# A change to a kernel

A Trainium2 kernel in raw Bass. Each change is traced through the code before it is run; then its result is given, and at the end why.

## The inputs

From the reference program:

~~~python
D_MODEL = 1024
BATCH = 1
SEQ = 256
DEPTH = 1
HEAD_DIM = 64
D_MIX = D_MODEL
N_HEADS_A = (D_MIX // 2) // HEAD_DIM
N_KV_A = 2
N_HEADS_B = (D_MIX // 2) // HEAD_DIM
DILATED_CONFIGS = ((128, 1), (512, 4), (2048, 16))
Q_BLOCK = 128
GRID_W = 64
ROPE_THETA = 10000.0
D_FF = 2816
EPS = 1e-6
NEG_INF = -1e30
A_Q = N_HEADS_A * HEAD_DIM
A_KV = N_KV_A * HEAD_DIM
B_QKV = N_HEADS_B * HEAD_DIM
QKV_COLS = A_Q + 2 * A_KV + 3 * B_QKV
QKV_SPLITS = (A_Q, A_Q + A_KV, A_Q + 2 * A_KV, A_Q + 2 * A_KV + B_QKV, A_Q + 2 * A_KV + 2 * B_QKV)
DEPTH_2 = 2
RG_WIDTH = 512
RG_HEADS = 8
RG_HEAD_DIM = RG_WIDTH // RG_HEADS
RG_CONV = 4
RG_C = 8.0
SB_HEADS = 8
SB_HEAD_DIM = 64
SB_WIDTH = SB_HEADS * SB_HEAD_DIM
SB_QBLOCK = 128
AB_IN = 2 * RG_WIDTH + 3 * SB_WIDTH
AB_MIX = RG_WIDTH + SB_WIDTH
S5_WIDTH = 512
S5_GROUP = 16
S5_GROUPS = S5_WIDTH // S5_GROUP
S5_STATE = 64
MOBA_HEADS = 4
MOBA_HEAD_DIM = 128
MOBA_WIDTH = MOBA_HEADS * MOBA_HEAD_DIM
MOBA_BLOCK = 256
MOBA_TOPK = 3
def setup_inputs(seed=0):
    out = dict(first_inputs(seed))
    for name, value in second_inputs(seed + 1).items():
        if name != "x":
            out[name + "_2"] = value
    return out
def setup_inputs(seed=0):
    import zlib
    import numpy as np
    out = dict(_drawn_inputs(seed))
    spreads = {}
    factors = {'ffn1_post_g': 3.761,
     'mix_post_g': 3.157,
     'q_norm_g': 5.809,
     'k_norm_g': 5.641,
     'ffn2_pre_g': 5.547,
     'ffn2_post_g': 7.597,
     'ab_norm_2': 8.0,
     'ab_conv_b_2': 4.82,
     'ab_gate_a_b_2': 29.134,
     'ab_gate_x_b_2': 24.065,
     'cd_norm_2': 124.736,
     'cd_lam_re_2': 64.0,
     'cd_lam_im_2': 37.76,
     'cd_log_dt_2': 45.064,
     'cd_b_re_2': 53.344,
     'cd_b_im_2': 51.032,
     'cd_c_re_2': 54.144,
     'cd_c_im_2': 52.552,
     'cd_glu_b_2': 200.0,
     'ffn_norm_2': 21.382,
     'final_norm_2': 192.588}
    for name, (base, spread) in spreads.items():
        noise = np.random.default_rng([zlib.crc32(name.encode()), seed]).standard_normal(out[name].shape)
        drawn = base * np.exp(spread * noise) if base else spread * noise
        out[name] = __import__('jax').numpy.asarray(drawn.astype(out[name].dtype))
    for name, factor in factors.items():
        out[name] = (out[name] * factor).astype(out[name].dtype)
    return out
~~~

## The kernel

This version passes the check below. Parts that the changes do not touch are left out, as marked.

~~~python
from contextlib import ExitStack
import math
import numpy as np
import concourse.bass as bass
from concourse import mybir
F32 = mybir.dt.float32
F32R = mybir.dt.float32r
ACT = mybir.ActivationFunctionType
ALU = mybir.AluOpType
AX = mybir.AxisListType
P = 128
SEQ = 256
TT = SEQ // P
D = 1024
KC = D // P
FF = 2816
FCH = FF // P
HD = 64
EPS = 1e-6
NEG = -1e30
GU = 2 * KC * P
# ... lines 22 to 32 left out
COL_GAIN = 0
# ... lines 34 to 39 left out
COL_GLUB = COL_DSKIP + 4
# ... lines 41 to 44 left out
COL_HALFPI = COL_SEL + 2
COL_EPS = COL_HALFPI + 1
N_COLS = COL_EPS + 2
# ... lines 48 to 54 stand in the diff
BOTH = (((2, 20),),) * 4
def both_at(f, i):
    return any(first <= i < end for first, end in BOTH[f])
def both_count(f, i):
    return sum(min(max((i if g == f else FCH) - first, 0), end - first) for g in range(f + 1) for first, end in BOTH[g])
ROPES = (2, 0, 1, 3, 5, 4, 6)
ROPE_AT = (0, 1, 2, 3, 4, 6, 7)
# ... lines 62 to 74 left out
FFN_ITEM = [part_base("ffn", n) for n in range(4)]
MIX_ITEM = [part_base("mix", n) for n in range(3)]
# ... lines 77 to 83 stand in the diff
class Step:
    def __init__(self, sem):
# ... lines 86 to 89 left out
    def done(self, engine):
        engine.wait_ge(self.sem, self.count)
def build(nc, a):
    with ExitStack() as ctx:
# ... lines 94 to 98 left out
        hT_both = sb("hT", [P, KC, 2, SEQ], F32R)
        hT = [hT_both[:, :, part, :] for part in range(2)]
        gu_raw = sb("gu_raw", [P, 2, GU])
        dn_raw = sb("dn_raw", [P, 2, D])
        gu = [sb("gu_" + part, [P, 2, GU], F32R) for part in ("high", "low")]
# ... lines 104 to 108 left out
        ident = sb("ident", [P, P])
# ... lines 110 to 119 left out
        ps = ctx.enter_context(nc.psum_tensor("ps", [P, 8 * 512], F32))
        def bank(i, n=1):
            return ps[:, i * 512:(i + n) * 512]
# ... lines 123 to 140 left out
        squares = scratch[:, 5632:5632 + 2048].rearrange("p (k n) -> p k n", k=4)
# ... lines 142 to 151 left out
        vA = take(TT * P).rearrange("p (t n) -> p t n", t=TT)
        vB = take(TT * 512).rearrange("p (t n) -> p t n", t=TT)
        raw = take(2 * 512).rearrange("p (r n) -> p r n", r=2)
# ... lines 155 to 171 left out
        after = at[0]
# ... lines 173 to 192 left out
        after = at[0]
# ... lines 194 to 197 left out
        st = {n: small[:, 160 + 2 * k:162 + 2 * k + 2 * (n in ("ss", "pss"))] for k, n in
# ... lines 199 to 204 left out
        s5p = {n: small[:, 182 + 16 * k:198 + 16 * k] for k, n in
               enumerate(["sin", "cos", "re1", "im1", "re2", "im2", "re3", "im3", "re4", "im4"])}
        def col(k, n=1):
            return cols[:, k:k + n]
# ... lines 209 to 214 stand in the diff
            "sq_done", "std_ready", "last_half", "half_high", "rinv_ready", "rB_psum", "rB_ready", "hT_psum", "hT_high", "hT_low",
            "gate_scaled", "gate_sum", "up_sum", "gate_rest", "up_rest", "gelu_done", "vfree",
# ... lines 217 to 223 stand in the diff
            "tables_ready", "exp_dt", "lam_e", "lam_den", "lam_rden", "lam_s", "s5_arg", "s5_trig", "s5_rden", "angles", "trig",
            "zeroed", "conv_done", "gates_done", "rg_act", "rg_q", "rg_sqrt", "rg_ix", "rg_y", "rg_high", "rg_done",
# ... lines 226 to 230 left out
        gu_loaded = [s["gu_loaded0"], s["gu_loaded1"]]
        dn_loaded = [s["dn_loaded0"], s["dn_loaded1"]]
        def loaded(item):
            return 16 * (item // 2 + 1)
# ... lines 235 to 238 left out
        PASSES = ((0, 0), (0, 1), (1, 0))
        def wait_used(engine, g):
            for f in range(4):
                if FFN_ITEM[f] <= g < FFN_ITEM[f] + FCH:
                    engine.wait_ge(s["up_ready"], FCH * f + g - FFN_ITEM[f] + 1)
            for m in range(3):
                if MIX_ITEM[m] <= g < MIX_ITEM[m] + MIX_IN[m] + MIX_OUT:
                    engine.wait_ge(s["proj_done"], UNITS[m] + g - MIX_ITEM[m] + 1)
        def wait_bank(engine, p, k):
            n = p // 2
            if p % 2 == 0:
                engine.wait_ge(*((s["ffn_bank"], 3 * n + k + 1) if k < 3 else (s["down_done"], FCH * (n + 1))))
            elif k < 2:
                engine.wait_ge(s["mix_t0"], 2 * n + k + 1)
# ... lines 253 to 264 stand in the diff
            elif m == 1:
                if j < 8:
                    engine.wait_ge(s["vfree"], j + 1)
                else:
                    engine.wait_ge(s["proj_free"], j - 5)
            elif j in (4, 7):
                engine.wait_ge(s["proj_free"], 5 if j == 4 else 6)
            else:
                engine.wait_ge(s["vfree"], 8 + (j + 1 if j < 4 else j))
        def rope_heads(r):
            return 2 if r == 2 else 4
# ... lines 276 to 287 left out
        def by_gate(buffer):
            return buffer[:, 0, :].rearrange("p (w n) -> p w n", w=2)
# ... lines 290 to 297 stand in the diff
            sp_.dma_start(ident[:, :], a["ident"]).then_inc(s["ident_loaded"], 16)
            first_item = a["wgu"][0].rearrange("p (w n) -> p w n", w=2)
            for h, arrived in enumerate(("first_loaded", "gu_loaded0")):
                hs = slice(h * 512, h * 512 + 512)
                sp_.dma_start(x[:, :, hs], a["x"][:, :, hs]).then_inc(s["x_loaded%d" % h], 16)
                sp_.dma_start(by_gate(gu_raw)[:, :, hs], first_item[:, :, hs]).then_inc(s[arrived], 16)
# ... lines 304 to 309 stand in the diff
                        u, c = first_out + (g - first_out) // 2 * 2, out_half(m, g - first_out) * 1024
                        sp_.dma_start(gu_raw[:, slot, :].rearrange("p (u n) -> p u n", u=2),
                                      a["wgu"][u:u + 2, :, c:c + 1024].rearrange("u p n -> p u n")) \
                           .then_inc(gu_loaded[slot], 16)
                        return
                sp_.dma_start(gu_raw[:, slot, :], a["wgu"][stored_at(g) if isinstance(g, int) else g]).then_inc(gu_loaded[slot], 16)
            def load_dn(d, slot, guard=True):
                if guard:
                    sp_.wait_ge(s["dn_split"], d - 1)
                sp_.dma_start(dn_raw[:, slot, :], a["wdn"][d]).then_inc(dn_loaded[slot], 16)
# ... lines 320 to 341 left out
            for name, value, t, half in (("final_act", 1, 0, 0), ("final_dve", 1, 1, 0), ("final_dve", 2, 1, 1)):
                hs = slice(half * 512, half * 512 + 512)
                sp_.wait_ge(s[name], value)
                sp_.dma_start(a["out"][:, t, hs], postw[:, t, hs]).then_inc(s["out_stored"], 16)
            sp_.wait_ge(s["out_stored"], 16 * 2 * TT)
        @block.tensor
        def _(pe):
            def transposes(n, t, h):
                for c in range(4 * h, 4 * h + 4):
                    if c % 4 == 0 and n == 0:
# ... lines 352 to 360 stand in the diff
                    nc.tensor.matmul(bank(b)[:, SEQ:SEQ + P], ident[:, :], ident[:, :], start=True, stop=True)
            def broadcast_rinv(k, b):
                pe.wait_ge(s["rinv_ready"], TT * (0, 2, 3, 4, 5, 6)[k] + TT)
                for t in range(TT):
                    i = nc.tensor.matmul(bank(b)[:, t * P:(t + 1) * P],
                                         st["rinv"][:, t:t + 1].broadcast_to([P, P]), ident[:, :],
# ... lines 367 to 373 stand in the diff
                else:
                    pe.wait_ge(s["gu_split"], item + 1)
                if not isinstance(G, int) or G >= 2:
                    pe.wait_ge(s["prod_done"], G - 1)
                for w in range(2):
                    if first == 0 and w == 1:
                        pe.wait_ge(s["gu_split"], item + 1)
# ... lines 381 to 469 left out
                down_end(G0 + FCH - 2)
            def project(m, v, feature, halves=range(2)):
# ... lines 472 to 478 stand in the diff
                        for pw_, px in PASSES:
                            wk = gu[pw_][:, sl, k * SEQ:(k + 1) * SEQ]
                            cut_ = slice(h * P, (h + 1) * P)
                            lhsT, rhs = ((wk[:, cut_], hT[px][:, k, :]) if feature
                                         else (hT[px][:, k, cut_], wk))
                            i = nc.tensor.matmul(unit_bank(v)[:, h * SEQ:(h + 1) * SEQ], lhsT, rhs,
                                                 start=(pw_, px, k) == (0, 0, 0),
                                                 stop=(pw_, px, k) == (1, 0, KC - 1))
                if h == 1:
                    i.then_inc(s["proj_done"], 1)
            def project_first(m, n, feature, after_three):
                item = MIX_ITEM[m]
                sl = item % 2
                pe.wait_ge(s["gu_split"], item + 1)
                for k in range(KC):
                    wait_hT(n, k)
                    if k == 3:
                        after_three()
                    for h in range(2):
                        for pw_, px in PASSES:
                            wk = gu[pw_][:, sl, k * SEQ:(k + 1) * SEQ]
                            cut_ = slice(h * P, (h + 1) * P)
                            lhsT, rhs = ((wk[:, cut_], hT[px][:, k, :]) if feature
                                         else (hT[px][:, k, cut_], wk))
                            i = nc.tensor.matmul(unit_bank(0)[:, h * SEQ:(h + 1) * SEQ], lhsT, rhs,
# ... lines 504 to 509 stand in the diff
            def rope_transposes(k):
                pe.wait_ge(s["rop_ready"], k + 1)
                if k:
                    pe.wait_ge(s["ropT_evac"], k)
                w = rope_heads(ROPES[k]) * HD
                for c in range(w // P):
                    for t in range(TT):
                        i = nc.tensor.transpose(bank(2)[:, c * SEQ + t * P:c * SEQ + (t + 1) * P],
                                                rop[:, k % 2, t * w + c * P:t * w + (c + 1) * P], ident[:, :])
                i.then_inc(s["ropT_psum"], 1)
# ... lines 520 to 604 left out
            pe.wait_ge(s["ident_loaded"], 16)
            for t in range(TT):
# ... lines 607 to 623 stand in the diff
            rope_transposes(3)
            pair_transposes(0)
            project(0, 6, False, (0,))
# ... lines 627 to 858 left out
        def _(act):
# ... lines 860 to 878 left out
            def gu_high(g):
                if g >= 2:
                    wait_used(act, g - 2)
                act.wait_ge(gu_loaded[g % 2], loaded(g))
                nc.scalar.activation(gu[0][:, g % 2, :], gu_raw[:, g % 2, :], ACT.Copy) \
                  .then_inc(s["gu_high"], 1)
            def gu_high_half(g, w):
                wait_used(act, g - 2)
                act.wait_ge(gu_loaded[g % 2], loaded(g))
# ... lines 888 to 893 stand in the diff
            def warm_sqrt():
                step.mark(nc.scalar.activation(st["warm"][:, 0:1], col(COL_HALFPI), ACT.Sqrt))
                step.done(act)
            def norm(n, tiles=range(TT)):
                for t in tiles:
                    if n == 0:
                        act.wait_ge(s["x_loaded%d" % t], 16)
                    else:
                        for half in range(2):
                            wait_x(act, n - 1, 2 * t + half)
                    nc.scalar.activation(postw[:, t, :], x[:, t, :], ACT.Square,
                                         accum_out=st["ss"][:, t:t + 1]).then_inc(s["sq_done"], 1)
                    act.wait_ge(s["sq_done"], TT * n + t + 1)
                    nc.scalar.activation(st["std"][:, t:t + 1], st["ss"][:, t:t + 1], ACT.Sqrt,
                                         scale=1.0 / D, bias=col(COL_EPS)).then_inc(s["std_ready"], 1)
            def norm_last():
# ... lines 910 to 914 left out
                nc.scalar.activation(st["std"][:, 0:1], st["ss"][:, 0:1], ACT.Sqrt,
                                     scale=1.0 / D, bias=col(COL_EPS)).then_inc(s["std_ready"], 1)
                wait_x(act, 6, 2)
                nc.scalar.activation(squares[:, 2, :], x[:, 1, 0:512], ACT.Square,
                                     accum_out=st["ss"][:, 2:3]).then_inc(s["sq_done"], 1)
                act.wait_ge(s["sq_done"], TT * N_NORM + 2)
                act.wait_ge(s["final_mean"], 1)
                nc.scalar.activation(st["std"][:, 1:2], st["ss"][:, 2:3], ACT.Sqrt,
                                     scale=1.0 / D, bias=st["mean0"][:, 0:1]).then_inc(s["std_ready"], 1)
                act.wait_ge(s["rinv_ready"], TT * N_NORM + 1)
                for k in range(2):
                    act.wait_ge(s["final_gain"], k + 1)
                    hs = slice(k * 512, k * 512 + 512)
                    nc.scalar.activation(postw[:, 0, hs], postw[:, 0, hs], ACT.Copy,
# ... lines 929 to 934 stand in the diff
                    nc.scalar.activation(hT[0][:, c, :], chunk(n, c), ACT.Copy, scale=col(COL_GAIN + n * KC + c)) \
                      .then_inc(s["hT_high"], 1)
            def ffn(f, side={}):
                base, G0 = FFN_ITEM[f], FCH * f
                def step_of(i, r=None, at=0):
                    both = both_at(f, at)
# ... lines 941 to 999 left out
            def evacuate(m, v, dst):
                act.wait_ge(s["proj_done"], UNITS[m] + v + 1)
                for t in range(TT):
                    i = nc.scalar.activation(dst[:, t, :], bank(v % 2)[:, t * SEQ:(t + 1) * SEQ], ACT.Copy,
                                             scale=st["rinv"][:, t:t + 1])
# ... lines 1005 to 1010 stand in the diff
                    act.wait_ge(s["gained"], 4 * p + t + 1)
# ... lines 1012 to 1018 stand in the diff
                t, first = k // 2, k % 2 == 0
# ... lines 1020 to 1026 stand in the diff
                    step.done(act)
                else:
                    nc.scalar.activation(st["pstd"][:, t:t + 1], st["pss"][:, k:k + 1], ACT.Sqrt, scale=1.0 / D,
                                         bias=st["pmean0"][:, t:t + 1]).then_inc(s["pstd_ready"], 1)
            def head_exps(m):
                act.wait_ge(s["max_ready"], PAIRS + m + 1)
                for t in range(TT):
                    to = probs[m][:, t * SEQ:(t + 1) * SEQ]
                    i = nc.scalar.activation(to, to, ACT.Exp, bias=stat[:, m, t:t + 1], scale=1.0,
                                             accum_out=stat[:, m, 2 + t:3 + t])
# ... lines 1037 to 1048 left out
            for k in range(4):
                if k == 2:
                    act.wait_ge(gu_loaded[0], loaded(0))
                ks = slice(k * 256, k * 256 + 256)
                nc.scalar.activation(by_gate(gu[0])[:, :, ks], by_gate(gu_raw)[:, :, ks], ACT.Copy) \
                  .then_inc(s["first_high" if k < 3 else "gu_high"], 1)
                norm_out(0, range(2 * k, 2 * k + 2))
            act.wait_ge(gu_loaded[1], loaded(1))
            for w, done in enumerate(("first_high", "gu_high")):
                nc.scalar.activation(gu[0][:, 1, w * 1024:w * 1024 + 1024], gu_raw[:, 1, w * 1024:w * 1024 + 1024],
                                     ACT.Copy).then_inc(s[done], 1)
            dn_high_first(0)
            norm(0)
            step.mark(nc.scalar.activation(st["warm"][:, 0:1], col(COL_HALFPI), ACT.Silu))
# ... lines 1063 to 1073 stand in the diff
                nc.scalar.activation(rope_dst(ROPES[k]), bank(2)[:, 0:n * SEQ]
                                     .rearrange("p (c q) -> p c q", q=SEQ), ACT.Copy) \
                  .then_inc(s["ropT_evac"], 1)
            def rope_raw(k):
                v, r = ROPE_AT[k], ROPES[k]
                if k >= 2:
                    act.wait_ge(s["rop_ready"], k - 1)
# ... lines 1081 to 1095 stand in the diff
                nc.scalar.activation(qk["std"][:, 0:nh], qk["var"][:, 0:nh], ACT.Sqrt).then_inc(s["qkstd_ready"], 1)
            def values_in(v):
                act.wait_ge(s["proj_done"], v + 1)
                c = 0 if v == 5 else SEQ
                for t in range(TT):
                    i = nc.scalar.activation(vB[:, t, c:c + SEQ], bank(v % 2)[:, t * SEQ:(t + 1) * SEQ], ACT.Copy,
                                             scale=st["rinv"][:, t:t + 1])
                i.then_inc(s["proj_free"], 1)
            def pair_exps(p):
# ... lines 1105 to 1107 left out
                for e in range(2):
                    for t in range(TT):
                        to = pair_probs[:, p % 2, 2 * SEQ * e + t * SEQ:2 * SEQ * e + (t + 1) * SEQ]
                        dense = p < PAIRS // 2
                        i = nc.scalar.activation(
                            to, bank(4 + e)[:, t * SEQ:(t + 1) * SEQ] if dense else to, ACT.Exp,
                            bias=pair_stat(p, 0)[:, e, t:t + 1], scale=HD ** -0.5 if dense else 1.0,
                            accum_out=pair_stat(p, 2)[:, e, t:t + 1])
                i.then_inc(s["p_ready"], 1)
            def pair_pT_out(p):
# ... lines 1118 to 1120 left out
                nc.scalar.activation(pair_pT[:, p % 2, :], bank(6, 2), ACT.Copy).then_inc(s["pt_ready"], 1)
            def pair_high(p):
                act.wait_ge(s["v_done"], p + 1)
# ... lines 1124 to 1138 stand in the diff
            next_high(4)
            rope_in_out(2)
# ... lines 1141 to 1223 left out
            def next_high(v):
                gu_high(MIX_ITEM[1] + v + 2)
# ... lines 1226 to 1373 left out
        def _(dve):
# ... lines 1375 to 1379 left out
            def gu_low_half(g, w):
# ... lines 1381 to 1383 left out
                if w == 1:
                    i.then_inc(s["gu_split"], 1)
# ... lines 1386 to 1388 left out
            def next_splits(f):
                dve.wait_ge(s["dn_high"], FCH * f + 1)
                nc.vector.tensor_tensor(dn[1][:, 0, :], dn_raw[:, 0, :], dn[0][:, 0, :], ALU.subtract) \
                  .then_inc(s["dn_split"], 1)
            def low_of(c, src, name, value, done, dst=hT):
# ... lines 1394 to 1407 stand in the diff
                    nc.vector.scalar_tensor_tensor(
                        hT[1][:, c, :], chunk(n, c),
                        col(COL_GAIN + n * KC + c), hT[0][:, c, :], ALU.mult, ALU.subtract) \
                      .then_inc(s["hT_low"], 1)
            def norm_final():
# ... lines 1413 to 1415 left out
                nc.vector.tensor_tensor_reduce(out=squares[:, 3, :], in0=x[:, 1, 512:], in1=x[:, 1, 512:], scale=1.0,
                                               scalar=0.0, op0=ALU.mult, op1=ALU.add,
                                               accum_out=st["ss"][:, 3:4]).then_inc(s["final_square"], 1)
# ... lines 1419 to 1428 left out
                    nc.vector.scalar_tensor_tensor(postw[:, 1, hs], x[:, 1, hs], st["rinv"][:, 1:2],
                                                   gpost[:, 1, hs], ALU.mult, ALU.mult).then_inc(s["final_dve"], 1)
# ... lines 1431 to 1512 left out
            def gained(p, k):
                t, hs = half_of(k)
                if p % 2:
                    i = nc.vector.tensor_tensor(postw[:, t, hs], bank(k), gpost[:, p % 2, hs], ALU.mult)
                else:
                    i = nc.vector.scalar_tensor_tensor(postw[:, t, hs], bank(k), st["rinv"][:, t:t + 1],
                                                       gpost[:, p % 2, hs], ALU.mult, ALU.mult)
                i.then_inc(s["gained"], 1)
            def row_factor(p, t):
                dve.wait_ge(s["pstd_ready"], TT * p + t + 1)
                step.mark(nc.vector.reciprocal(st["prinv"][:, t:t + 1], st["pstd"][:, t:t + 1]))
# ... lines 1524 to 1530 stand in the diff
                t, hs = half_of(k)
                wait_bank(dve, p, k)
                if p % 2:
                    i = nc.vector.tensor_tensor(x[:, t, hs], x[:, t, hs], bank(k), ALU.add)
                else:
# ... lines 1536 to 1543 stand in the diff
                row_factor(p, 0)
                normed_x(p, 0)
                gained(p, 1)
                row_factor(p, 1)
                normed_x(p, 2)
                normed_x(p, 1)
                norm_low(p + 1, range(2))
                gained(p, 3)
                norm_low(p + 1, range(2, 3))
                normed_x(p, 3)
                norm_low(p + 1, range(3, KC))
                norm_rows(p + 1)
# ... lines 1556 to 1576 left out
            for k in range(4):
                dve.wait_ge(*((s["first_high"], k + 1) if k < 3 else (s["gu_high"], 1)))
                ks = slice(k * 256, k * 256 + 256)
                nc.vector.tensor_tensor(by_gate(gu[1])[:, :, ks], by_gate(gu_raw)[:, :, ks], by_gate(gu[0])[:, :, ks],
                                        ALU.subtract).then_inc(s["first_low" if k < 3 else "gu_split"], 1)
# ... lines 1582 to 1584 left out
            dve.wait_ge(s["gu_high"], 2)
            gu_low_half(1, 1)
# ... lines 1587 to 1593 stand in the diff
                    nh = tab.shape[3]
                    for t in range(TT):
                        i = nc.vector.tensor_tensor(
                            tab[:, part, t, :, :],
# ... lines 1598 to 1603 stand in the diff
            dve.wait_ge(s["s5_arg"], 1)
            nc.vector.reciprocal(s5c[:, 2, :], chw[:, 4, :]).then_inc(s["s5_rden"], 1)
            def flat(tab):
                return tab.rearrange("p t h d -> p (t h d)")
            def rope_squares(k):
                w = TT * rope_heads(ROPES[k]) * HD
                src, sq = raw[:, k % 2, 0:w], kTB.rearrange("p c q -> p (c q)")[:, 0:w]
                dve.wait_ge(s["raw_ready"], k + 1)
                step.mark(nc.vector.tensor_tensor(sq, src, src, ALU.mult))
                step.done(dve)
                step.mark(nc.vector.tensor_reduce(qk["ss"][:, 0:w // HD], sq.rearrange("p (h d) -> p h d", d=HD),
                                                  AX.X, ALU.add))
                step.done(dve)
                nc.vector.tensor_scalar(qk["var"][:, 0:w // HD], qk["ss"][:, 0:w // HD], 1.0 / HD, EPS,
                                        ALU.mult, ALU.add).then_inc(s["qkvar_ready"], 1)
# ... lines 1619 to 1649 left out
            def next_low(v):
                gu_low(MIX_ITEM[0] + v + 2)
            def pair_max(p):
# ... lines 1653 to 1661 left out
                for e in range(2):
                    for t in range(TT):
                        f = 2 * SEQ * e + t * SEQ
                        step.mark(nc.vector.tensor_tensor_reduce(
                            out=pair_probs[:, p % 2, f:f + SEQ], in0=bank(4 + e)[:, t * SEQ:(t + 1) * SEQ],
                            in1=biasB[:, t, :], scale=HD ** -0.5, scalar=-3e38, op0=ALU.add, op1=ALU.max,
                            accum_out=top[:, e, t:t + 1]))
# ... lines 1669 to 1677 left out
            def pair_low(p):
                dve.wait_ge(s["o_high"], p + 1)
# ... lines 1680 to 1694 stand in the diff
            next_low(3)
            rope_sum(3)
# ... lines 1697 to 1729 left out
            pair_low(6)
            out_low(0, 0)
# ... lines 1732 to 1751 stand in the diff
            normed_x(1, 3)
            norm_low(2, range(4))
            dve.wait_ge(s["gu_high"], FFN_ITEM[1] + 2)
# ... lines 1755 to 1766 left out
            def next_low(v):
                gu_low(MIX_ITEM[1] + v + 2)
# ... lines 1769 to 2154 left out
    wgu = np.concatenate([
        ffn_gu(w["ffn1_w_gate"][0], w["ffn1_w_up"][0]),
        mix_gu([qa, qkv[:, 512:], wo]),
        ffn_gu(w["ffn2_w_gate"][0], w["ffn2_w_up"][0]),
        mix_gu([ab, w["ab_w_out_2"][0]]),
        ffn_gu(w["ffn_w_gate_2"][0], w["ffn_w_up_2"][0]),
# ... lines 2161 to 2245 left out
~~~

## The check

Each version is built for the chip and then run in the instruction-level simulator with its race detector on. The run must end, and the outputs must be finite and agree with the reference within bounds. A version can fail by a data race, a semaphore race, a deadlock, NaN or inf, wrong values, a read of memory that it has not written, or a refusal by the build. The simulator fills memory that was never written with NaN and refuses most reads of bytes that still belong to an earlier tile.

## Change 1, to the kernel above

~~~diff
--- before.py
+++ after.py
@@ -48,7 +48,7 @@
 MIX_IN = (9, 10, 8)
 MIX_OUT = 4
 PAIRS = 8
-ORDER0 = (2, 0, 1, 3, 5, 7, 4, 6, 8)
+ORDER0 = (None, None, None, None, 5, 7, 4, 6, 8)
 ORDER1 = (0, 1, 4, 6, 5, 7, 2, 3, 8, 9)
 ORDER2 = (0, 1, 2, 4, 6, 3, 5, 7)
 HEADS = 4
@@ -77,7 +77,7 @@
 N_ITEMS = FFN_ITEM[3] + FCH
 def stored_at(item):
     for m, order in enumerate((ORDER0, ORDER1, ORDER2)):
-        if 0 <= item - MIX_ITEM[m] < len(order):
+        if 0 <= item - MIX_ITEM[m] < len(order) and order[item - MIX_ITEM[m]] is not None:
             return MIX_ITEM[m] + order[item - MIX_ITEM[m]]
     return item
 UNITS = [sum(MIX_IN[:m]) + MIX_OUT * m for m in range(4)]
@@ -209,6 +209,7 @@
         def in_time(v):
             return v.rearrange("p (b s) -> p s b", b=S5_T)
         s = {n: sem(n) for n in [
+            "tile_psum", "tile_high", "tile_low", "pair_t0", "pair_half",
             "x_loaded0", "x_loaded1", "early_loaded", "s5c_loaded", "late_loaded", "ab_loaded", "cd_loaded",
             "biasM_loaded", "gu_loaded0", "gu_loaded1", "dn_loaded0", "dn_loaded1", "gpost_loaded", "gpost_ffn2", "gpost_final", "out_stored",
             "ident_loaded", "first_loaded", "first_high", "first_low", "filler_set",
@@ -217,7 +218,7 @@
             "gu_high", "gu_split", "dn_high", "dn_split",
             "gate_ready", "up_ready", "silu_ready", "prod_done", "act_high", "act_ready", "down_done",
             "ffn_bank", "mix_t0",
-            "psq_done", "pstd_ready", "gained", "x_ready", "final_square", "final_mean", "final_gain", "final_dve", "final_act",
+            "psq_done", "pstd_ready", "gained", "x_ready", "final_square", "final_mean", "post_mean", "final_gain", "final_dve", "final_act",
             "proj_done", "proj_free", "raw_ready", "qkvar_ready", "qkstd_ready", "xn_ready", "t2_ready",
             "rop_ready", "ropT_psum", "ropT_evac",
             "s_ready", "max_ready", "p_ready", "pn_ready", "pt_psum", "pt_ready", "v_done", "o_high", "o_ready",
@@ -253,12 +254,20 @@
             else:
                 engine.wait_ge(s["proj_done"], UNITS[n] + MIX_IN[n] + 2 if k == 2 else UNITS[n + 1])
         def wait_x(engine, p, k):
-            order = (0, 1, 2, 3) if p in (1, 6) else (0, 2, 1, 3)
+            order = (0, 1, 2, 3) if p in (0, 1, 6) else (0, 2, 1, 3)
             engine.wait_ge(s["x_ready"], 4 * p + order.index(k) + 1)
         def unit_bank(pos):
             return ps[:, 256:768] if pos == 0 else bank(3) if pos == 1 else bank(pos % 2)
+        def pair_of(pair, t):
+            return bank(2 + 4 * pair + t)
+        def tile_chunk(t, c):
+            return (bank(4 + c) if c < 4 else bank(c % 2)[:, c // 2 % 2 * P:])[:, 0:P]
+        def by_pair(buffer, slot):
+            return buffer[:, slot, :].rearrange("p (u n) -> p u n", u=2)
         def wait_unit(engine, m, j):
-            if m == 0 and j in ROPE_AT:
+            if m == 0 and j == "pair 0":
+                engine.wait_ge(s["raw_ready"], 2)
+            elif m == 0 and j in ROPE_AT:
                 engine.wait_ge(s["raw_ready"], ROPE_AT.index(j) + 1)
             elif m == 0:
                 engine.wait_ge(s["proj_free"], 1 if j == 5 else 2)
@@ -290,8 +299,10 @@
         def chunk(n, c):
             return ps[:, 512 * (4 + c % 4) + c // 4 * SEQ:][:, 0:SEQ] if n in (1, 3) else \
                 ps[:, 2048 + c * SEQ:2048 + (c + 1) * SEQ]
+        def hT_base(n):
+            return KC * (n - (n > 1))
         def chunk_done(n, c):
-            return KC * n + (c if n in (1, 3) else c // 2 * 2 + 1) + 1
+            return hT_base(n) + (c if n in (1, 3) else c // 2 * 2 + 1) + 1
         block = ctx.enter_context(nc.Block())
         @block.sync
         def _(sp_):
@@ -304,6 +315,12 @@
             def load_gu(g, slot, guard=True):
                 if guard:
                     sp_.wait_ge(s["gu_split"], g - 1)
+                if isinstance(g, int) and 0 <= g - MIX_ITEM[0] < 4:
+                    u, c = MIX_ITEM[0] + (g - MIX_ITEM[0]) // 2, (g - MIX_ITEM[0]) % 2 * 1024
+                    sp_.dma_start(by_pair(gu_raw, slot),
+                                  a["wgu"][u:u + 3:2, :, c:c + 1024].rearrange("u p n -> p u n")) \
+                       .then_inc(gu_loaded[slot], 16)
+                    return
                 for m in range(3):
                     first_out = MIX_ITEM[m] + MIX_IN[m]
                     if isinstance(g, int) and first_out <= g < first_out + MIX_OUT:
@@ -352,9 +369,11 @@
                         pe.wait_ge(s["x_loaded%d" % h], 16)
                     elif c % 4 == 0:
                         wait_x(pe, n - 1, 2 * t + h)
-                    i = nc.tensor.transpose(chunk(n, c)[:, t * P:(t + 1) * P], x[:, t, c * P:(c + 1) * P],
-                                            ident[:, :])
-                    if t == 1:
+                    to = tile_chunk(t, c) if n == 1 else chunk(n, c)[:, t * P:(t + 1) * P]
+                    i = nc.tensor.transpose(to, x[:, t, c * P:(c + 1) * P], ident[:, :])
+                    if n == 1:
+                        i.then_inc(s["tile_psum"], 1)
+                    elif t == 1:
                         i.then_inc(s["hT_psum"], 1)
             def fill(n, b):
                 for _ in range(n):
@@ -367,7 +386,7 @@
                                          start=True, stop=True)
                 i.then_inc(s["rB_psum"], 1)
             def wait_hT(n, k):
-                pe.wait_ge(s["hT_low"], KC * n + k + 1)
+                pe.wait_ge(s["hT_low"], hT_base(n) + k + 1)
             def gate_up(h, sl, item, G, both=False, first=None, between=None):
                 if first == 0:
                     pe.wait_ge(s["first_low"], 4)
@@ -472,7 +491,9 @@
                 item = MIX_ITEM[m] + v
                 sl = item % 2
                 pe.wait_ge(s["gu_split"], item + 1)
-                if v >= 2:
+                if (m, v) in ((0, 4), (0, 5)):
+                    wait_unit(pe, 0, "pair 0")
+                elif v >= 2:
                     wait_unit(pe, m, 0 if v < 4 else v - 2)
                 for h in halves:
                     for k in range(KC):
@@ -504,6 +525,24 @@
                                                  start=(pw_, px, k) == (0, 0, 0),
                                                  stop=(pw_, px, k) == (1, 0, KC - 1))
                 i.then_inc(s["proj_done"], 1)
+            def pair_unit(pair, q, t, ks, ready=None):
+                item = MIX_ITEM[0] + 2 * pair + q
+                for k in ks:
+                    if pair == 1 and t == 0 and q == 0 and k % 4 in (0, 2):
+                        pe.wait_ge(*((s["pair_half"], 1) if k == 0 else (s["gu_split"], item + 1)))
+                    elif k % 4 == 0:
+                        pe.wait_ge(s["gu_split"], item + 1)
+                    if ready is not None:
+                        pe.wait_ge(*ready(k))
+                    for pw_, px in PASSES:
+                        both = gu[pw_][:, item % 2, :].rearrange("p (u k n) -> p k u n", u=2, k=4)[:, k % 4]
+                        i = nc.tensor.matmul(pair_of(pair, t).rearrange("p (u n) -> p u n", u=2),
+                                             hT[px][:, k, t * P:(t + 1) * P], both,
+                                             start=(pw_, px, k) == (0, 0, 0), stop=(pw_, px, k) == (1, 0, KC - 1))
+                if t == 1:
+                    i.then_inc(s["proj_done"], 1)
+                elif ks[-1] == KC - 1:
+                    i.then_inc(s["pair_t0"], 1)
             def rest_of_x(n):
                 transposes(n, 0, 1)
                 transposes(n, 1, 1)
@@ -607,17 +646,29 @@
                 transposes(0, t, 0)
             fill(7, 1)
             ffn(0, 0, lambda: rest_of_x(0))
-            fill(5, 7)
+            def chunk_of(t):
+                return lambda k: (s["tile_low"], KC * t + k + 1)
+            fill(3, 7)
             transposes(1, 0, 0)
-            fill(3, 7)
+            transposes(1, 0, 1)
+            pe.wait_ge(s["gained"], 3)
+            pair_unit(0, 0, 0, range(4), chunk_of(0))
+            pair_unit(0, 1, 0, range(4, 5), chunk_of(0))
             transposes(1, 1, 0)
-            project_first(0, 1, False, lambda: rest_of_x(1))
-            for v in range(1, 3):
-                project(0, v, False)
-            for k in range(3):
-                rope_transposes(k)
-                if k < 2:
-                    project(0, 3 + k, False)
+            pair_unit(0, 1, 0, range(5, 7), chunk_of(0))
+            pe.wait_ge(s["tile_low"], KC)
+            transposes(1, 1, 1)
+            pair_unit(0, 1, 0, range(7, 8), chunk_of(0))
+            for q in range(2):
+                pair_unit(0, q, 1, range(4 * q, 4 * q + 4), chunk_of(1))
+            pair_unit(1, 0, 0, range(4))
+            pair_unit(1, 0, 1, range(4))
+            pair_unit(1, 1, 0, range(4, 8))
+            rope_transposes(0)
+            pair_unit(1, 1, 1, range(4, 8))
+            rope_transposes(1)
+            project(0, 4, False)
+            rope_transposes(2)
             pair_scores(0)
             project(0, 5, False)
             pair_scores(1)
@@ -888,6 +939,13 @@
                 ws = slice(w * 1024, w * 1024 + 1024)
                 nc.scalar.activation(gu[0][:, g % 2, ws], gu_raw[:, g % 2, ws], ACT.Copy) \
                   .then_inc(s["half_high" if w == 0 else "gu_high"], 1)
+            def pair_high_half(w):
+                g = MIX_ITEM[0] + 2
+                wait_used(act, g - 2)
+                act.wait_ge(gu_loaded[g % 2], loaded(g))
+                ks = slice(w * 512, w * 512 + 512)
+                nc.scalar.activation(by_pair(gu[0], g % 2)[:, :, ks], by_pair(gu_raw, g % 2)[:, :, ks], ACT.Copy) \
+                  .then_inc(s["half_high" if w == 0 else "gu_high"], 1)
             def dn_high_first(f):
                 act.wait_ge(dn_loaded[0], loaded(FCH * f))
                 nc.scalar.activation(dn[0][:, 0, :], dn_raw[:, 0, :], ACT.Copy).then_inc(s["dn_high"], 1)
@@ -929,6 +987,14 @@
                                          scale=st["rinv"][:, 0:1]).then_inc(s["final_act"], 1)
                 act.wait_ge(s["final_act"], 2)
                 act.dma_start(a["out"][:, 0, 512:], postw[:, 0, 512:]).then_inc(s["out_stored"], 16)
+            def tile_out(n, t):
+                ts_ = slice(t * P, (t + 1) * P)
+                for c in range(KC):
+                    act.wait_ge(s["tile_psum"], KC * t + (c + 1 if c < 4 else KC))
+                    if c >= 6:
+                        act.wait_ge(s["tile_low"], KC * t + c - 1)
+                    nc.scalar.activation(hT[0][:, c, ts_], tile_chunk(t, c), ACT.Copy,
+                                         scale=col(COL_GAIN + n * KC + c)).then_inc(s["tile_high"], 1)
             def norm_out(n, chunks=range(KC)):
                 for c in chunks:
                     act.wait_ge(s["hT_psum"], chunk_done(n, c))
@@ -1005,6 +1071,18 @@
                 i.then_inc(s["proj_free"], 1)
             def out_high(m, u):
                 gu_high(MIX_ITEM[m] + MIX_IN[m] + u + 2)
+            def post_ffn_square(k):
+                t = k // 2
+                wait_bank(act, 0, k)
+                if k == 1:
+                    act.wait_ge(s["gained"], 1)
+                nc.scalar.activation(squares[:, k, :], bank(k), ACT.Square, scale=st["rinv"][:, t:t + 1],
+                                     accum_out=st["pss"][:, k:k + 1]).then_inc(s["psq_done"], 1)
+                if k % 2:
+                    act.wait_ge(s["psq_done"], k + 1)
+                    act.wait_ge(s["post_mean"], t + 1)
+                    nc.scalar.activation(st["pstd"][:, t:t + 1], st["pss"][:, k:k + 1], ACT.Sqrt, scale=4.0 / D,
+                                         bias=st["pmean0"][:, t:t + 1]).then_inc(s["pstd_ready"], 1)
             def post_ffn(p):
                 for t in range(TT):
                     wait_bank(act, p, 2 * t + 1)
@@ -1012,7 +1090,7 @@
                     nc.scalar.activation(squares[:, 2 * t:2 * t + 2, :].rearrange("p k n -> p (k n)"), bank(2 * t, 2),
                                          ACT.Square, scale=st["rinv"][:, t:t + 1],
                                          accum_out=st["pss"][:, t:t + 1]).then_inc(s["psq_done"], 1)
-                    act.wait_ge(s["psq_done"], 3 * p + t + 1)
+                    act.wait_ge(s["psq_done"], 3 * p + t + 3)
                     nc.scalar.activation(st["pstd"][:, t:t + 1], st["pss"][:, t:t + 1], ACT.Sqrt,
                                          scale=4.0 / D, bias=col(COL_EPS + 1)).then_inc(s["pstd_ready"], 1)
             def post_mix_square(k):
@@ -1020,7 +1098,7 @@
                 wait_bank(act, 1, k)
                 nc.scalar.activation(squares[:, k, :], bank(k), ACT.Square,
                                      accum_out=st["pss"][:, k:k + 1]).then_inc(s["psq_done"], 1)
-                act.wait_ge(s["psq_done"], 2 + (0, 2, 1, 3)[k] + 1)
+                act.wait_ge(s["psq_done"], 4 + (0, 2, 1, 3)[k] + 1)
                 if first:
                     step.mark(nc.scalar.activation(st["pmean0"][:, t:t + 1], st["pss"][:, k:k + 1], ACT.Identity,
                                                    scale=1.0 / D, bias=col(COL_EPS)))
@@ -1063,11 +1141,11 @@
             step.done(act)
             ffn(0, {2: post_gains, 4: space_constants, 6: mix_constants, 8: first_exps})
             warm_sqrt()
-            post_ffn(0)
-            norm_out(1, range(4))
-            norm(1, (0,))
-            norm_out(1, range(4, KC))
-            norm(1, (1,))
+            for k in range(2 * TT):
+                post_ffn_square(k)
+            for t in range(TT):
+                tile_out(1, t)
+                norm(1, (t,))
             def rope_in_out(k):
                 act.wait_ge(s["ropT_psum"], k + 1)
                 n = rope_heads(ROPES[k]) // 2
@@ -1081,15 +1159,25 @@
                 act.wait_ge(s["proj_done"], v + 1)
                 w = rope_heads(r) * HD
                 src = unit_bank(v).rearrange("p (t n) -> p t n", t=TT)
-                if k == 0:
-                    act.wait_ge(s["rinv_ready"], 4)
                 for t in range(TT):
-                    if r == 2:
-                        nc.scalar.activation(vA[:, t, :], src[:, t, P:2 * P], ACT.Copy,
-                                             scale=st["rinv"][:, t:t + 1])
                     i = nc.scalar.activation(raw[:, k % 2, t * w:(t + 1) * w], src[:, t, 0:w], ACT.Copy,
                                              scale=st["rinv"][:, t:t + 1])
                 i.then_inc(s["raw_ready"], 1)
+            def pair_raw(k, t):
+                pair, r = k // 2, ROPES[k]
+                act.wait_ge(*((s["pair_t0"], pair + 1) if t == 0 else (s["proj_done"], 2 * pair + 2)))
+                if k >= 2:
+                    act.wait_ge(s["rop_ready"], k - 1)
+                if k == 0:
+                    act.wait_ge(s["rinv_ready"], 3 + t)
+                w = rope_heads(r) * HD
+                src = pair_of(pair, t)[:, SEQ * (r in (2, 3)):]
+                if r == 2:
+                    nc.scalar.activation(vA[:, t, :], src[:, P:2 * P], ACT.Copy, scale=st["rinv"][:, t:t + 1])
+                i = nc.scalar.activation(raw[:, k % 2, t * w:(t + 1) * w], src[:, 0:w], ACT.Copy,
+                                         scale=st["rinv"][:, t:t + 1])
+                if t == 1:
+                    i.then_inc(s["raw_ready"], 1)
             def rope_std(k):
                 nh = TT * rope_heads(ROPES[k])
                 act.wait_ge(s["qkvar_ready"], k + 1)
@@ -1124,15 +1212,23 @@
                 nc.scalar.activation(oT[0][:, p, :], pair_bank(p)[:, 0:SEQ], ACT.Copy).then_inc(s["o_high"], 1)
             def next_high(v):
                 gu_high(MIX_ITEM[0] + v + 2)
-            for k in range(3):
-                rope_raw(k)
-                next_high(k)
-                if k == 2:
-                    rope_in_out(0)
-                rope_std(k)
+            for w in range(2):
+                pair_high_half(w)
+            for t in range(TT):
+                for k in range(2):
+                    pair_raw(k, t)
+            next_high(1)
+            rope_std(0)
+            rope_std(1)
+            next_high(2)
+            for t in range(TT):
+                pair_raw(2, t)
+            rope_in_out(0)
+            rope_std(2)
             step.mark(nc.scalar.activation(st["warm"][:, 0:1], col(COL_HALFPI), ACT.Exp))
             step.done(act)
-            rope_raw(3)
+            for t in range(TT):
+                pair_raw(3, t)
             next_high(3)
             rope_in_out(1)
             rope_raw(4)
@@ -1394,14 +1490,22 @@
                 dve.wait_ge(s[name], value)
                 nc.vector.tensor_tensor(dst[1][:, c, :], src, dst[0][:, c, :], ALU.subtract) \
                   .then_inc(s[done], 1)
-            def norm_rows(n):
-                for t in range(TT):
+            def norm_rows(n, tiles=range(TT)):
+                for t in tiles:
                     dve.wait_ge(s["std_ready"], TT * n + t + 1)
                     nc.vector.reciprocal(st["rinv"][:, t:t + 1], st["std"][:, t:t + 1]).then_inc(s["rinv_ready"], 1)
             def row_scale(k, b):
                 dve.wait_ge(s["rB_psum"], k + 1)
                 nc.vector.tensor_copy(rB[:, :], bank(b)[:, 0:SEQ]).then_inc(s["rB_ready"], 1)
                 dve.wait_ge(s["rB_ready"], k + 1)
+            def tile_low(n, t, chunks):
+                ts_ = slice(t * P, (t + 1) * P)
+                for c in chunks:
+                    dve.wait_ge(s["tile_high"], KC * t + c + 1)
+                    nc.vector.scalar_tensor_tensor(
+                        hT[1][:, c, ts_], tile_chunk(t, c),
+                        col(COL_GAIN + n * KC + c), hT[0][:, c, ts_], ALU.mult, ALU.subtract) \
+                      .then_inc(s["tile_low"], 1)
             def norm_low(n, chunks=range(KC)):
                 for c in chunks:
                     dve.wait_ge(s["hT_high"], chunk_done(n, c))
@@ -1524,7 +1628,7 @@
                 step.done(dve)
             def normed_x(p, k):
                 t, hs = half_of(k)
-                dve.wait_ge(s["gained"], 4 * p + (0, 2, 1, 3)[k] + 1)
+                dve.wait_ge(s["gained"], 4 * p + (1, 0, 2, 3)[k] + 1 if p == 0 else 4 * p + (0, 2, 1, 3)[k] + 1)
                 nc.vector.scalar_tensor_tensor(x[:, t, hs], postw[:, t, hs], st["prinv"][:, t:t + 1], x[:, t, hs],
                                                ALU.mult, ALU.add).then_inc(s["x_ready"], 1)
             def plain_x(p, k):
@@ -1536,8 +1640,33 @@
                     i = nc.vector.scalar_tensor_tensor(x[:, t, hs], bank(k), st["rinv"][:, t:t + 1], x[:, t, hs],
                                                        ALU.mult, ALU.add)
                 i.then_inc(s["x_ready"], 1)
+            def post_mean(t):
+                dve.wait_ge(s["psq_done"], 2 * t + 1)
+                nc.vector.tensor_scalar(st["pmean0"][:, t:t + 1], st["pss"][:, 2 * t:2 * t + 1], 4.0 / D, 4 * EPS,
+                                        ALU.mult, ALU.add).then_inc(s["post_mean"], 1)
+            def after_first_ffn():
+                dve.wait_ge(s["gpost_loaded"], 32)
+                wait_bank(dve, 0, 1)
+                gained(0, 1)
+                post_mean(0)
+                gained(0, 0)
+                row_factor(0, 0)
+                normed_x(0, 0)
+                normed_x(0, 1)
+                post_mean(1)
+                gained(0, 2)
+                tile_low(1, 0, range(2))
+                dve.wait_ge(s["psq_done"], 4)
+                gained(0, 3)
+                row_factor(0, 1)
+                normed_x(0, 2)
+                tile_low(1, 0, range(2, 4))
+                normed_x(0, 3)
+                tile_low(1, 0, range(4, KC))
+                norm_rows(1, (0,))
+                tile_low(1, 1, range(KC))
             def after_ffn(p):
-                dve.wait_ge(s["gpost_loaded"], 32) if p == 0 else dve.wait_ge(s["gpost_ffn2"], 16)
+                dve.wait_ge(s["gpost_ffn2"], 16)
                 for k in (0, 2):
                     wait_bank(dve, p, k)
                     gained(p, k)
@@ -1587,7 +1716,7 @@
             next_splits(0)
             norm_rows(0)
             ffn(0)
-            after_ffn(0)
+            after_first_ffn()
             dve.wait_ge(s["late_loaded"], 64)
             for tab, g in ((rope_q, 0), (rope_k, 2)):
                 for part in range(2):
@@ -1598,6 +1727,15 @@
                             axial[:, part, t, :].unsqueeze(1).broadcast_to([P, nh, HD]),
                             qkg[:, g + part, :].unsqueeze(1).broadcast_to([P, nh, HD]), ALU.mult)
             i.then_inc(s["tables_ready"], 1)
+            norm_rows(1, (1,))
+            for w, (name, value, done) in enumerate((("half_high", 1, "pair_half"),
+                                                     ("gu_high", MIX_ITEM[0] + 3, "gu_split"))):
+                dve.wait_ge(s[name], value)
+                ks = slice(w * 512, w * 512 + 512)
+                nc.vector.tensor_tensor(by_pair(gu[1], MIX_ITEM[0] % 2)[:, :, ks],
+                                        by_pair(gu_raw, MIX_ITEM[0] % 2)[:, :, ks],
+                                        by_pair(gu[0], MIX_ITEM[0] % 2)[:, :, ks],
+                                        ALU.subtract).then_inc(s[done], 1)
             dve.wait_ge(s["tables_ready"], 1)
             dve.wait_ge(s["lam_den"], 1)
             nc.vector.reciprocal(lam["den"], lam["den"]).then_inc(s["lam_rden"], 1)
@@ -1680,15 +1818,14 @@
                 nc.vector.tensor_tensor(oT[1][:, p, :], pair_bank(p)[:, 0:SEQ], oT[0][:, p, :], ALU.subtract) \
                   .then_inc(s["o_ready"], 1)
             rope_squares(0)
-            next_low(0)
+            next_low(1)
             rope_turn(0)
             rope_squares(1)
             rope_sum(0)
-            next_low(1)
             rope_turn(1)
-            rope_squares(2)
             rope_sum(1)
             next_low(2)
+            rope_squares(2)
             rope_turn(2)
             rope_sum(2)
             rope_turn(3)
@@ -1732,20 +1869,20 @@
             pair_low(7)
             out_low(0, 1)
             dve.wait_ge(s["gpost_loaded"], 32)
-            dve.wait_ge(s["psq_done"], 3)
+            dve.wait_ge(s["psq_done"], 5)
             gained(1, 0)
-            dve.wait_ge(s["psq_done"], 4)
+            dve.wait_ge(s["psq_done"], 6)
             gained(1, 2)
-            dve.wait_ge(s["half_high"], 1)
+            dve.wait_ge(s["half_high"], 2)
             gu_low_half(FFN_ITEM[1], 0)
             dve.wait_ge(s["gu_high"], FFN_ITEM[1] + 1)
             gu_low_half(FFN_ITEM[1], 1)
-            dve.wait_ge(s["psq_done"], 5)
+            dve.wait_ge(s["psq_done"], 7)
             gained(1, 1)
             row_factor(1, 0)
             normed_x(1, 0)
             normed_x(1, 1)
-            dve.wait_ge(s["psq_done"], 6)
+            dve.wait_ge(s["psq_done"], 8)
             gained(1, 3)
             row_factor(1, 1)
             normed_x(1, 2)
~~~

### Trace

1. Hunks in order.
- `ORDER0` gets four `None`; `stored_at` skips them.
- Semaphores `tile_psum`, `tile_high`, `tile_low`, `pair_t0`, `pair_half`, `post_mean` are added.
- `wait_x` orders p=0 as 0,1,2,3. `pair_of` names banks 2,3 and 6,7; `tile_chunk` names banks 4–7 and 0,1. `wait_unit` gains "pair 0".
- `hT_base` removes n=1 from the hT counts.
- `load_gu` loads items 22–25 as half-units of two stored units.
- PE: `transposes(1,…)` uses `tile_psum`; `pair_unit` replaces units 0–3; the schedule after ffn 0 is new.
- ACT: `pair_high_half`, `tile_out`, `post_ffn_square`, `pair_raw`; `psq_done` thresholds rise by 2.
- DVE: `norm_rows` takes tiles; `tile_low`, `post_mean`, `after_first_ffn`; item 24 is split in halves; rope order and psq/half_high counts move.

2. Weight layout. `u:u+3:2` gives stored units 0,2 for g=22,23 and 1,3 for g=24,25, with columns 0 or 1024. Each unit is k-major in 256s, so a half holds four k. `"p (u k n) -> p k u n"` with `k % 4` picks 2×256 columns: 512 fp32 out, one bank. The first trip (q=0,k=0) starts, and k=7 stops. `pair_raw` offsets by SEQ for r=2 and r=3, the second unit of each pair; r=0 and r=1 take offset 0. The weights and consumers match.

3. Do `proj_done` and slot reuse still count? Calls with t=1 occur for (0,0),(0,1),(1,0),(1,1): values 1,2,3,4, one per item and after that item's t=0 reads. `wait_used(22)` therefore needs 1, and item 24 overwrites slot 0 only then. `pair_t0` becomes 1 at `range(7, 8)` and 2 at the second pair. Project 4 makes 5, as `rope_raw(4)` expects.

4. Post-FFN banks, ACT against DVE. The Trainium skill's PSUM page says two engines on one bank and quadrant collide, even read with read.
- Bank 1: DVE `gained(0, 1)` first; ACT waits `gained` 1 before its square.
- Bank 0: ACT first; `post_mean(0)` waits `psq_done` 1 before `gained(0, 0)`.
- Bank 2: `post_mean(1)` waits psq 3.
- Bank 3: `dve.wait_ge(s["psq_done"], 4)`.

All four banks are separated by a wait.

5. Values and cycles there. `pmean0 = pss*4/D + 4*EPS`; the sqrt adds the second half at `scale=4.0 / D`. Does DVE block ACT? ACT square 1 needs gained 1, then post_mean 1, both before `row_factor(0, 0)`. ACT square 3 needs post_mean 2, which precedes `tile_low(1, 0, range(2))`. No cycle exists. `gained` order is 1,0,2,3, and `(1, 0, 2, 3)[k]` is its inverse; x_ready follows 0,1,2,3.

6. Tile 0 transposes. `transposes(1, 0, 0)` waits x_ready 1 and writes banks 4–7. `transposes(1, 0, 1)` waits x_ready 2 and writes banks 0,1; x_ready 2 follows both `gained` reads and, through pstd, ACT's squares. ACT reads chunk c<4 after tile_psum c+1, while PE writes a different bank. From c=4 on it waits 8, so PE has finished banks 0,1. Chunk 6 shares bank 0 with 4: ACT waits tile_low 5. Chunk 7 waits tile_low 6, covering 5 in bank 1.

7. Tile 1 reuses the columns. `transposes(1, 1, 0)` comes after a pair unit that waited tile_low 5, so chunks 0–3 were read by both engines. `transposes(1, 1, 1)` comes after `pe.wait_ge(s["tile_low"], KC)`. For t=1, c=6 ACT waits 13 and c=7 waits 14; the last tile_low is 16. The reuse is guarded.

8. Pair 0 banks. Bank 2 is opened after `gained` 3, which follows psq 3. Bank 3 opens at tile_low 9, which is after `gained(0, 3)` on DVE. The accumulation in bank 2 stays open while transposes write banks 0,1,4–7; `first_mm` clears only the bank written, so the partial sum survives. Banks 6,7 open for pair 1 after tile_low 16, so chunks 2,3 are finished.

9. Norm rows. `norm(1, (0,))` waits x_ready 1,2 before overwriting `postw[:, 0, :]`. `norm_rows(1, (0,))` waits std_ready 3; old rinv readers on ACT come before that increment. `pair_raw(0, t)` waits rinv_ready 3 and 4. DVE gives 4 after the tables, waiting std_ready 4 from ACT's `norm(1, (1,))`, which itself waits nothing later on DVE.

10. Item 24. ACT half_high 1, then gu_high 25. DVE subtracts each half and raises pair_half 1, gu_split 25. PE at k=0 waits pair_half, at k=2 gu_split 25; columns 0–511 of each u hold k=0,1. The later half_high wait was raised to 2, and `next_low(0)` is gone since item 24 is split here. Any other half_high user is left out of the printed lines.

11. Rope loop for deadlock. ACT: raw 0 and 1 (raw_ready 1,2), item 25, std 0. DVE: squares 0, low 25 (gu_high 26), turn 0, squares 1, sum 0 (rop_ready 1), turn 1, sum 1, low 26, squares 2. ACT std 1 follows qkvar 2; item 26 needs proj_done 3, whose PE matmuls need only gu_split 25. Raw 2 at t=1 needs proj_done 4: PE passes `rope_transposes(0)` on rop_ready 1, and `pair_unit(1, 1, 0…)` on gu_split 26. Then rope_in_out 0, std 2, raw 3 on rop_ready 2. `rope_transposes(1)` waits ropT_evac 1, given after raw 2. Project 4 needs gu_split 27, from low 26, before squares 2. The chain advances throughout.

12. Could `rope_transposes(0)` overwrite bank 2 before ACT read both of pair 0's slices? rop_ready 1 comes from sum 0, behind squares 1, which waits raw_ready 2; ACT's reads of bank 2 precede that increment on ACT's strict FIFO. Likewise pair 1's banks 6,7 are reused by `pair_transposes(0)` only after `rope_transposes(3)` and raw_ready 4. Project 4 and 5 use banks 0,1, free after tile_low 16.

13. Counts downstream. hT_psum, hT_high and hT_low skip n=1: n=2 starts at 8, n=3 at 16, via `hT_base` in both `wait_hT` and `chunk_done`. psq_done has 4 for p=0, so post-mix starts at 5 and `post_ffn(2)` at 3·2+0+3 = 9. `gained`, x_ready and pstd_ready totals are unchanged. `wait_unit(0, 4)` for v=6 needs raw_ready 5, still correct.

14. Operands: `tile_low` has one PSUM tensor input, with the other operands in SBUF. GpSimd's waits and the total of semaphores are left out of the printed lines.

15. No fault follows from the printed lines. The riskiest new access is tile 1's transposes over banks 0,1; `pe.wait_ge(s["tile_low"], KC)` closes it. The forecast is a pass, with residual doubt over counts in unprinted lines.

Verdict before the run: it passes the check (chance of passing: 82 in 100).

### Result

The version passed the check.

## Why change 1 passed

A near version failed with a data race:

~~~text
PsumBankConflict: PSUM bank conflict (core 0): Activation READ(ps) and the earlier PE WRITE(ps) both use PSUM bank 4, partitions 0-31, and nothing orders them: the earlier instruction is PE instruction #1072 and engine Activation is only synchronized with PE instructions through #1068.
Prior Instruction I-789 :  PE Matmult wait:S[x_ready]>=2 out=[dt.float32@ps_set+2304:[[4096, 128], [1, 128]]] in=[dt.float32@ident_set:[[128, 128], [1, 128]], dt.float32@x_set+512:[[2048, 128], [1, 128]]] start_tensor_calc=True stop_tensor_calc=True is_transpose=True tile_size=(128, 128) tile_position=(0, 0)  update:S[tile_psum]++1
[cut]
~~~

From that version to this one (the hunks that bear on the fault; one other is left out):

~~~diff
--- before.py
+++ after.py
@@ -260,5 +260,7 @@
             return ps[:, 256:768] if pos == 0 else bank(3) if pos == 1 else bank(pos % 2)
         def pair_of(pair, t):
-            return bank(6 * pair + t)
+            return bank(2 + 4 * pair + t)
+        def tile_chunk(t, c):
+            return (bank(4 + c) if c < 4 else bank(c % 2)[:, c // 2 % 2 * P:])[:, 0:P]
         def by_pair(buffer, slot):
             return buffer[:, slot, :].rearrange("p (u n) -> p u n", u=2)
@@ -368,6 +370,6 @@
                     elif c % 4 == 0:
                         wait_x(pe, n - 1, 2 * t + h)
-                    i = nc.tensor.transpose(chunk(n, c)[:, t * P:(t + 1) * P], x[:, t, c * P:(c + 1) * P],
-                                            ident[:, :])
+                    to = tile_chunk(t, c) if n == 1 else chunk(n, c)[:, t * P:(t + 1) * P]
+                    i = nc.tensor.transpose(to, x[:, t, c * P:(c + 1) * P], ident[:, :])
                     if n == 1:
                         i.then_inc(s["tile_psum"], 1)
@@ -647,11 +649,13 @@
             def chunk_of(t):
                 return lambda k: (s["tile_low"], KC * t + k + 1)
+            fill(3, 7)
             transposes(1, 0, 0)
             transposes(1, 0, 1)
-            fill(3, 0)
+            pe.wait_ge(s["gained"], 3)
             pair_unit(0, 0, 0, range(4), chunk_of(0))
             pair_unit(0, 1, 0, range(4, 5), chunk_of(0))
             transposes(1, 1, 0)
             pair_unit(0, 1, 0, range(5, 7), chunk_of(0))
+            pe.wait_ge(s["tile_low"], KC)
             transposes(1, 1, 1)
             pair_unit(0, 1, 0, range(7, 8), chunk_of(0))
@@ -987,6 +991,8 @@
                 ts_ = slice(t * P, (t + 1) * P)
                 for c in range(KC):
-                    act.wait_ge(s["tile_psum"], KC * t + c + 1)
-                    nc.scalar.activation(hT[0][:, c, ts_], chunk(n, c)[:, ts_], ACT.Copy,
+                    act.wait_ge(s["tile_psum"], KC * t + (c + 1 if c < 4 else KC))
+                    if c >= 6:
+                        act.wait_ge(s["tile_low"], KC * t + c - 1)
+                    nc.scalar.activation(hT[0][:, c, ts_], tile_chunk(t, c), ACT.Copy,
                                          scale=col(COL_GAIN + n * KC + c)).then_inc(s["tile_high"], 1)
             def norm_out(n, chunks=range(KC)):
~~~

The deciding rule comes from the PSUM page and the message: two engines may not use one bank and quadrant unordered, whatever the columns.

ACT begins draining tile 0 while PE is still transposing its second half, so this is where it could most easily break. In the near version both used `chunk(1, c)`, which puts chunks 0 and 4 in bank 4, and ACT waited only `KC * t + c + 1`. The message fits exactly: the PE write at `ps_set+2304` is 2048+256, chunk 4 in bank 4. ACT is synchronized with PE only through #1068 and the write is #1072, four PE instructions later, so the unnamed ACT read is likely chunk 0.

In this version `tile_chunk` sends chunks 0–3 to banks 4–7 and chunks 4–7 to banks 0 and 1. An early ACT read after `tile_psum` c+1 therefore never meets PE's later writes of the same tile. Banks 0 and 1 each hold two chunks, so ACT waits for `KC` transposes from c=4 on. `if c >= 6` then waits `tile_low` 5 and 6 for tile 0, so DVE has left chunk 4 before ACT reads 6, and chunk 5 before 7.

For tile 1, the pair unit's `tile_low` 5 guards banks 4–7, and `pe.wait_ge(s["tile_low"], KC)` guards banks 0 and 1.

The trace in hindsight. The forecast was right. Step 6 decided it: it separated ACT's early reads from PE's writes by bank, then closed the shared banks 0 and 1 with the `KC`, 5 and 6 waits. Step 7 carried this to tile 1 with 13 and 14. Steps 10 and 14 left open unprinted users of `half_high`, GpSimd's waits and the semaphore total; the pass settles them for the build and simulator. A chip run is not run.

To carry over. When a drain starts before all transposes of a tile are issued, map every chunk to its PSUM bank and check that each early read shares no bank with a later write that nothing orders after it, and that chunks sharing a bank are ordered between all the engines that use it.
